# A change to a kernel

A Trainium2 kernel in Tile for eight cores. Each change is traced through the code before it is run; then its result is given, and at the end why.

## The inputs

From the reference program:

~~~python
D_MODEL = 2048
BATCH = 1
SEQ = 256
DEPTH = 2
GRID_W = 64
CTX_LEN = 256
N_MIXERS = 3
HEAD_DIM = 128
N_HEADS = D_MODEL // HEAD_DIM
N_KV_HEADS = 4
GQA_GROUP = N_HEADS // N_KV_HEADS
Q_BLOCK = 128
ROPE_THETA = 10000.0
D_FF = -(-8 * D_MODEL // (3 * 256)) * 256
HYENA_EMB = 33
HYENA_ORDER = 64
HYENA_FAST_DECAY = 0.3
HYENA_SLOW_DECAY = 1.5
HYENA_TARGET = 1e-2
N_MOD = 6
NORM_EPS = 1e-6
F32 = jnp.float32
kernel_name = 'hybrid_hyena_shortconv_gqa_dit_trunk'
_drawn_inputs = setup_float32
def setup_float32(seed: int = 0) -> dict:
    key = jax.random.key(0)
    n_a = len(range(0, DEPTH, N_MIXERS))
    n_b = len(range(1, DEPTH, N_MIXERS))
    n_c = len(range(2, DEPTH, N_MIXERS))
    keys = iter(jax.random.split(key, 40))
    def nrm(shape, scale):
        return jax.random.normal(next(keys), shape, F32) * scale
    d, f = D_MODEL, D_FF
    qkv_cols = (N_HEADS + 2 * N_KV_HEADS) * HEAD_DIM
    return {
        'x': nrm((BATCH, SEQ, d), 1.0),
        'c': nrm((BATCH, d), 1.0),
        'ctx': nrm((BATCH, CTX_LEN, d), 1.0),
        'c_ctx': nrm((d,), 1.0),
        'norm1_g': 1.0 + nrm((DEPTH, d), 0.02),
        'norm2_g': 1.0 + nrm((DEPTH, d), 0.02),
        'w_mod': nrm((DEPTH, d, N_MOD * d), 0.5 * d ** -0.5),
        'b_mod': nrm((DEPTH, N_MOD * d), 0.02),
        'ffn_w_gate': nrm((DEPTH, d, f), d ** -0.5),
        'ffn_w_up': nrm((DEPTH, d, f), d ** -0.5),
        'ffn_w_down': nrm((DEPTH, f, d), f ** -0.5),
        'hy_w_in': nrm((n_a, d, 3 * d), d ** -0.5),
        'hy_b_in': nrm((n_a, 3 * d), 0.02),
        'hy_short_w': nrm((n_a, 3, 3 * d), 3 ** -0.5),
        'hy_short_b': nrm((n_a, 3 * d), 0.02),
        'hy_f_w1': nrm((n_a, HYENA_EMB, HYENA_ORDER), HYENA_EMB ** -0.5),
        'hy_f_b1': nrm((n_a, HYENA_ORDER), 0.1),
        'hy_f_w2': nrm((n_a, HYENA_ORDER, HYENA_ORDER), HYENA_ORDER ** -0.5),
        'hy_f_b2': nrm((n_a, HYENA_ORDER), 0.1),
        'hy_f_w3': nrm((n_a, HYENA_ORDER, HYENA_ORDER), HYENA_ORDER ** -0.5),
        'hy_f_b3': nrm((n_a, HYENA_ORDER), 0.1),
        'hy_f_w4': nrm((n_a, HYENA_ORDER, 2 * d), 0.01),
        'hy_f_freq': 1.0 + nrm((n_a, HYENA_ORDER), 0.02),
        'hy_skip': nrm((n_a, d), 1.0),
        'hy_w_out': nrm((n_a, d, d), d ** -0.5),
        'hy_b_out': nrm((n_a, d), 0.02),
        'sc_w_in': nrm((n_b, d, 3 * d), d ** -0.5),
        'sc_conv_w': nrm((n_b, 3, d), 3 ** -0.5),
        'sc_w_out': nrm((n_b, d, d), d ** -0.5),
        'at_w_qkv': nrm((n_c, d, qkv_cols), d ** -0.5),
        'at_q_g': 1.0 + nrm((n_c, HEAD_DIM), 0.02),
        'at_k_g': 1.0 + nrm((n_c, HEAD_DIM), 0.02),
        'at_w_o': nrm((n_c, d, d), d ** -0.5),
        'final_g': 1.0 + nrm((d,), 0.02),
    }
def setup_float32(seed=0):
    import zlib
    import numpy as np
    out = dict(_drawn_inputs(seed))
    spreads = {}
    factors = {'norm1_g': 2.882,
     'norm2_g': 6.739,
     'hy_b_in': 3.446,
     'hy_short_b': 3.93,
     'hy_f_b1': 3.921,
     'hy_f_b2': 3.534,
     'hy_f_b3': 2.883,
     'hy_f_freq': 8.0,
     'hy_b_out': 45.847,
     'final_g': 8.09}
    for name, (base, spread) in spreads.items():
        noise = np.random.default_rng([zlib.crc32(name.encode()), seed]).standard_normal(out[name].shape)
        drawn = base * np.exp(spread * noise) if base else spread * noise
        out[name] = jnp.asarray(drawn.astype(out[name].dtype))
    for name, factor in factors.items():
        out[name] = (out[name] * factor).astype(out[name].dtype)
    return out
def setup_inputs():
    return {k: jnp.asarray(v).astype(jnp.bfloat16) for k, v in setup_float32(0).items()}
~~~

## The kernel

This version passes the check below. Parts that the changes do not touch are left out, as marked.

~~~python
import math
import ml_dtypes
import numpy as np
import concourse.bass as bass
import concourse.tile as tile
from concourse import mybir
BF = mybir.dt.bfloat16
F32 = mybir.dt.float32
I32 = mybir.dt.int32
ACT = mybir.ActivationFunctionType
ALU = mybir.AluOpType
AX = mybir.AxisListType
ALL = ("core_a", "core_b", "hbm")
D = 2048
T = 256
FS = 704
EPS = 1e-6
GROUP = [list(range(8))]
V_BMOD, V_N1, V_N2, V_BIN, V_SW, V_SB, V_SKIP, V_BOUT, V_SCW, V_FG = (
    0, 12, 14, 16, 19, 28, 31, 32, 33, 36)
NV = 37
def input_shard_spec():
    return {
        "x": (None, None, ALL),
        "norm1_g": (None, ALL),
        "norm2_g": (None, ALL),
        "ffn_w_gate": (None, None, ALL),
        "ffn_w_up": (None, None, ALL),
        "ffn_w_down": (None, ALL, None),
        "hy_skip": (None, ALL),
        "hy_w_out": (None, None, ALL),
        "hy_b_out": (None, ALL),
        "sc_conv_w": (None, None, ALL),
        "sc_w_out": (None, None, ALL),
        "final_g": (ALL,),
    }
def _consts():
# ... lines 38 to 41 left out
    C = np.cos(ang)
    S = np.sin(ang)
# ... lines 44 to 58 left out
    decay = np.exp(-t * np.abs(deltas)[None, :]).astype(np.float32)
    b = lambda a: np.ascontiguousarray(a).astype(ml_dtypes.bfloat16)
    return dict(fwd=b(fwd), inv=b(inv), zT=np.ascontiguousarray(z.T), decay=b(decay),
                idb=b(np.eye(128)), idf=np.eye(128, dtype=np.float32))
def chunk(t0, n, pieces=None):
    st = n + 2 + (n % 2)
    pieces = pieces or [(t0, n)]
    return dict(t0=t0, n=n, st=st, pieces=pieces, L=2 * st + 2 * len(pieces))
def kernel(tc, ins, outs):
    nc = tc.nc
    with tc.manual_schedule(engines={mybir.EngineType.PE, mybir.EngineType.SP, mybir.EngineType.Pool}):
        _body(tc, nc, ins, outs[0])
def _body(tc, nc, ins, out):
    v_, s_, t_ = nc.vector, nc.scalar, nc.tensor
    cst = {k: nc.inline_tensor(a, name=f"c_{k}") for k, a in _consts().items()}
    pools = []
    def open_pool(cm):
        pools.append(cm)
        return cm.__enter__()
    one = open_pool(tc.sbuf_pool(name="one", bufs=1))
    wk = open_pool(tc.sbuf_pool(name="wk", bufs=2))
    w8p = open_pool(tc.sbuf_pool(name="w8p", bufs=11))
    wgp = open_pool(tc.sbuf_pool(name="wgp", bufs=1))
    pm = open_pool(tc.psum_pool(name="pm", bufs=6))
    px = open_pool(tc.psum_pool(name="px", bufs=2))
    def bank(shape=None, dt=F32):
        return pm.tile(shape or [128, 512], dt, name="mm", tag="mm")
    def misc(shape=None, dt=F32):
        return px.tile(shape or [128, 512], dt, name="ms", tag="ms")
    wdma = []
    def load(dst, src, depth=4):
        i = nc.sync.dma_start(out=dst, in_=src)
        if len(wdma) >= depth:
            tc.add_manual_dep(
                i.ins, wdma[-depth].ins.name,
                mybir.DependencyInfo(mybir.DependencyClass.Sync, mybir.DependencyReason.DATA),
                reason="throttle")
        wdma.append(i)
        return i
    pid = nc.sync.partition_id()
    def cols(ap, k):
        return ap[:, bass.ds(pid * 256 + k * D, 256)] if k is not None else ap[:, bass.ds(pid * 256, 256)]
    c_row = one.tile([16, 128], BF, name="c_row")
    s_.dma_start(out=c_row[:], in_=ins["c"].rearrange("o (k p) -> (o k) p", p=128))
    hA = w8p.tile([128, 4096], BF, name="w8", tag="w8")
    fwd = hA[:, 0:1024].rearrange("p (a f) -> p a f", a=2)
    inv = hA[:, 1024:2048].rearrange("p (a f) -> p a f", a=2)
    s_.dma_start(out=fwd, in_=cst["fwd"].rearrange("(a p) f -> p a f", p=128))
    idb = one.tile([128, 128], BF, name="idb")
    s_.dma_start(out=idb[:], in_=cst["idb"][:, :])
    vr0 = one.tile([16, 256], BF, name="vr0")
    s_.dma_start(out=vr0[V_N1:V_N1 + 2, :], in_=ins["norm1_g"][:, :])
    s_.dma_start(out=vr0[V_N2:V_N2 + 2, :], in_=ins["norm2_g"][:, :])
    hB = w8p.tile([128, 4096], BF, name="w8", tag="w8")
    x_tm = hB[:, 2048:2560].rearrange("p (a c) -> p a c", a=2)
    s_.dma_start(out=x_tm, in_=ins["x"].rearrange("o (t p) c -> p (o t) c", p=128))
    vrow = one.tile([NV - 16, 256], BF, name="vrow")
    def slot():
        return w8p.tile([128, 4096], BF, name="w8", tag="w8")
    wm, w_in, w_out, w_gu, w_dn = {}, {}, {}, {}, {}
    def load_cols(dst, src, k):
        v = dst[:].rearrange("p (kt c) -> p kt c", c=256)
        s2 = src.rearrange("(kt p) c -> p kt c", p=128)
        for h in range(4):
            sl = s2[:, 4 * h:4 * h + 4, :]
            load(v[:, 4 * h:4 * h + 4, :], sl if k is None else sl[:, :, bass.ds(pid * 256 + k * D, 256)])
        return v
    def load_mod(l, k):
        wm[l, k] = load_cols(slot(), ins["w_mod"][l], k)
    def load_in(l, k):
        w_in[l, k] = load_cols(slot(), ins["hy_w_in" if l == 0 else "sc_w_in"][0], k)
    def load_out(l):
        w_out[l] = load_cols(slot(), ins["hy_w_out" if l == 0 else "sc_w_out"][0], None)
    def load_gu(l):
        g = ins["ffn_w_gate"][l].rearrange("(kt p) c -> p kt c", p=128)
        u = ins["ffn_w_up"][l].rearrange("(kt p) c -> p kt c", p=128)
        tl = []
        for gi, (c0, w, step) in enumerate(((0, 320, 4), (320, 384, 4))):
            t = wgp.tile([128, 16, 2 * w], BF, name=f"gu{gi}", tag=f"gu{gi}")
            for h in range(0, 16, step):
                hs = slice(h, h + step)
                load(t[:, hs, 0:w], g[:, hs, c0:c0 + w])
                load(t[:, hs, w:2 * w], u[:, hs, c0:c0 + w])
            tl.append(t)
        w_gu[l] = tl
    def load_dn(l):
        src = ins["ffn_w_down"][l]
        tl = []
        for m in range(3):
            w = slot()[:].rearrange("p (a c) -> p a c", a=2)
            tl.append(w)
            if m == 2:
                v_.memset(w[0:64, 1, :], 0.0)
            for a in range(2):
                kt = 2 * m + a
                if kt < 5:
                    r0 = kt * 128 if kt < 2 else kt * 128 + 64
                    for hh in range(2):
                        cs = slice(hh * 1024, hh * 1024 + 1024)
                        load(w[:, a, cs], src[r0:r0 + 128, cs])
                else:
                    load(w[64:128, a, :], src[256:320, :])
        w_dn[l] = tl
    hC, hD = slot(), slot()
    for w in (hC, hD):
        v_.memset(w[:, 0:2], 0.0)
# ... lines 165 to 170 left out
    KA = hB[:, 0:1024].rearrange("p (a f) -> p a f", a=2)
    KB = hB[:, 1024:2048].rearrange("p (a f) -> p a f", a=2)
# ... lines 173 to 179 left out
    fw1 = one.tile([33, 64], BF, name="fw1")
    g_.dma_start(out=fw1[:], in_=ins["hy_f_w1"][0])
    g_.dma_start(out=zT, in_=cst["zT"][:, :])
    fv_row = one.tile([4, 64], BF, name="fv_row")
    fw23 = one.tile([64, 2, 64], BF, name="fw23")
# ... lines 185 to 188 left out
    idf = one.tile([128, 128], F32, name="idf")
    def vr(i, n):
        return vrow[i - 16:i - 16 + n, :]
    s_.dma_start(out=vr(V_SKIP, 1), in_=ins["hy_skip"][:, :])
    s_.dma_start(out=vr(V_BOUT, 1), in_=ins["hy_b_out"][:, :])
    s_.dma_start(out=vr(V_SCW, 3), in_=ins["sc_conv_w"][0])
    s_.dma_start(out=vr(V_FG, 1), in_=ins["final_g"].rearrange("(o c) -> o c", o=1))
# ... lines 196 to 227 left out
    ones_b = one.tile([128, 1], BF, name="ones_b")
    v_.memset(ones_b[:], 1.0)
    ones_f = one.tile([128, 128], F32, name="ones_f")
    v_.memset(ones_f[:], math.sqrt(D))
    sc = one.tile([128, 16], BF, name="sc")
# ... lines 233 to 235 left out
    xs = one.tile([128, 2, 256], F32, name="xs")
# ... lines 237 to 241 left out
    vc = one.tile([128, 2, NV], F32, name="vc")
    def vcol(idx, j):
        return vc[:, j, idx:idx + 1]
    md = one.tile([128, 2, 12], F32, name="md")
    def mod_mm(l, k):
        w = wm[l, k]
        p = misc()
        for j in range(2):
            for kt in range(16):
                t_.matmul(p[:, j:j + 1], w[:, kt, j * 128:(j + 1) * 128], sc[:, kt:kt + 1],
                          start=kt == 0, stop=kt == 15)
        i = l * 6 + k
        v_.tensor_tensor(md[:, :, i:i + 1], p[:, 0:2].unsqueeze(2), vc[:, :, V_BMOD + i:V_BMOD + i + 1], ALU.add)
    gg = one.tile([128, 2, 4], F32, name="gg")
    def make_g(i, l, k, vbase):
        m = l * 6 + k
        v_.scalar_tensor_tensor(gg[:, :, i:i + 1], md[:, :, m:m + 1], 1.0, vc[:, :, vbase + l:vbase + l + 1],
                                ALU.add, ALU.mult)
    mdc = lambda l, k: [md[:, j, l * 6 + k:l * 6 + k + 1] for j in range(2)]
    ggc = lambda i: [gg[:, j, i:i + 1] for j in range(2)]
    CH_IN = chunk(0, 256, [(0, 128), (128, 128)])
    CH0 = [chunk(0, 129, [(0, 128), (128, 1)]), chunk(129, 127)]
    CH1 = [chunk(0, 128), chunk(128, 128)]
    XL = 272
    buf_a = one.tile([128, 2, 8 * XL], BF, name="buf_a")
    buf_b = one.tile([128, 2, 8 * 260], BF, name="buf_b")
    r_in = buf_a[:].rearrange("p c f -> p (c f)")[:, 0:8 * 520].rearrange("p (r f) -> p r f", r=8)
    buf_c = one.tile([128, 2, 8 * XL], BF, name="buf_c")
    r_sh = one.tile([128, 8, 2], BF, name="r_sh")
    r_ya = [buf_a[:, c, :].rearrange("p (r f) -> p r f", r=8) for c in range(2)]
    r_yc = [buf_c[:, c, :].rearrange("p (r f) -> p r f", r=8) for c in range(2)]
    r_yl = [r_ya, r_yc]
    r_z = [buf_b[:, c, :].rearrange("p (r f) -> p r f", r=8) for c in range(2)]
    def gather(cc, i, dst, src):
        inc = cc.remote_dma_broadcast_einops(dst, src, remote_sem=cc.sems[i], repeat="R p f -> S p R f")
        cc.wait_inc(cc.sems[i], inc, acquire=[dst])
    def scatter(cc, i, dst, src):
        inc = cc.remote_dma_broadcast_einops(dst, src, remote_sem=cc.sems[i], rearrange="R p S f -> S p R f")
        cc.wait_inc(cc.sems[i], inc, acquire=[dst])
    def send_x(x, g, sh, ch):
        n, st, t0, L = ch["n"], ch["st"], ch["t0"], ch["L"]
        snd = wk.tile([128, 530], BF, name="snd", tag="snd")
        sq = wk.tile([128, 2, 256], BF, name="sq", tag="sq")
        v_.memset(snd[:, 0:L].rearrange("p (a b) -> p a b", b=2)[:, st:, :], 0.0)
        for j in range(2):
            v_.memset(snd[:, j * st + n:(j + 1) * st], 0.0)
            if sh is not None:
                v_.tensor_copy(snd[:, j * st + n:j * st + n + 1], sh[j])
        for j in range(2):
            s_.activation(sq[:, j, 0:n], x[:, j, t0:t0 + n], ACT.Square)
            v_.tensor_scalar(snd[:, j * st:j * st + n], x[:, j, t0:t0 + n], g[j], None, ALU.mult)
        return snd, sq
    def send_ss(cc, i, dst, snd, sq, ch, L=None):
        st, t0, L = ch["st"], ch["t0"], L or ch["L"]
        for q, (a, m) in enumerate(ch["pieces"]):
            p = misc()
            for j in range(2):
                t_.matmul(p[0:m, 0:1], sq[:, j, a - t0:a - t0 + m], ones_b[:], start=j == 0, stop=j == 1)
            o = 2 * st + 2 * q
            v_.tensor_copy(snd[0:m, o:o + 2].bitcast(F32), p[0:m, 0:1])
        gather(cc, i, dst[:, :, 0:L].bitcast(F32), snd[:, 0:L].bitcast(F32))
    def rstd(ssv, npc):
        rs = wk.tile([128, 2], F32, name="rs", tag="rs")
        v_.tensor_reduce(rs[:, 0:npc], ssv, AX.X, ALU.add)
        h = wk.tile([128, 2], F32, name="rsh", tag="rsh")
        v_.tensor_scalar(h[:, 0:npc], rs[:, 0:npc], D * EPS, 0.5, ALU.add, ALU.mult)
        y = wk.tile([128, 2], F32, name="rsy", tag="rsy")
        v_.tensor_scalar(y[:, 0:npc].bitcast(I32), h[:, 0:npc].bitcast(I32), -0.5, float(0x5F376908 - (1 << 22)),
                         ALU.mult, ALU.add)
        for cst_ in (1.50087896, 1.50000057):
            for q in range(npc):
                v_.scalar_tensor_tensor(rs[:, q:q + 1], y[:, q:q + 1], h[:, q:q + 1], y[:, q:q + 1], ALU.mult, ALU.mult)
            v_.scalar_tensor_tensor(y[:, 0:npc], rs[:, 0:npc], cst_, y[:, 0:npc], ALU.subtract, ALU.mult)
        return y
    def rstd_prep(dst, ch):
        st, L = ch["st"], ch["L"]
        y = rstd(dst[:, :, 2 * st:L].bitcast(F32).rearrange("p r i -> p i r"), len(ch["pieces"]))
        dgs = []
        for q, (a, m) in enumerate(ch["pieces"]):
            dg = wk.tile([128, 128], F32, name="dg", tag=f"dg{q}")
            v_.tensor_scalar(dg[0:m, 0:m], idf[0:m, 0:m], y[0:m, q:q + 1], None, ALU.mult)
            dgs.append(dg)
        return dgs
    def rstd_rows(dgs, ch):
        n = ch["n"]
        rb = wk.tile([128, 256], F32, name="rb", tag="rb")
        p = misc()
        for q, (a, m) in enumerate(ch["pieces"]):
            o = a - ch["t0"]
            t_.matmul(p[:, o:o + m], ones_f[0:m, :], dgs[q][0:m, 0:m], start=True, stop=True)
        v_.tensor_copy(rb[:, 0:n], p[:, 0:n])
        return rb
    def rhs(dst, ch, kt, extra=0):
        R, j, st = kt // 2, kt % 2, ch["st"]
        return dst[:, R, j * st:j * st + ch["n"] + extra]
    F = {}
    def filt_layer(li):
        if li == 0:
            w1f = one.tile([33, 64], F32, name="w1f")
            v_.tensor_copy(w1f[:], fw1[:])
            w23f = one.tile([64, 2, 64], F32, name="w23f")
            v_.tensor_copy(w23f[:], fw23[:])
            fv = one.tile([64, 4], F32, name="fv")
# ... lines 345 to 353 left out
        arg = wk.tile([128, 256], F32, name="arg", tag="t1")[0:64, :]
        v_.tensor_scalar(arg, p[0:64, 0:256], fv[:, li:li + 1], fv[:, 3:4], ALU.add, ALU.mult)
        kk = wk.tile([128, 256], F32, name="kk", tag="ca")[0:64, :]
# ... lines 357 to 361 left out
        else:
            F["h"] = one.tile([64, 256], BF, name="h_bf")
            s_.activation(F["h"][:], kk, ACT.Sin, scale=-6.283185)
    def filt_time():
        for tt in range(2):
            p = misc()
            t_.matmul(p[:, 0:512], F["h"][:, tt * 128:(tt + 1) * 128], fw4.rearrange("h b c -> h (b c)"),
                      start=True, stop=True)
            v_.tensor_tensor(kf[:, tt, :], p[:, 0:256], decay[:, tt, :], ALU.mult)
            v_.tensor_tensor(kb[:, tt, :], p[:, 256:512], decay[:, tt, :], ALU.mult)
            if tt == 0:
                nc.gpsimd.memset(kb[0:1, 0, :], 0.0)
            s_.activation(nkb[:, tt, :], kb[:, tt, :], ACT.Copy, scale=-1.0)
    def filt_spec(ft):
        p = misc()
        cs, ss = slice(ft * 128, (ft + 1) * 128), slice(256 + ft * 128, 256 + (ft + 1) * 128)
        for o, sl, kk in ((0, cs, kb), (256, ss, nkb)):
# ... lines 379 to 386 left out
        if ft == 0:
# ... lines 388 to 392 left out
            s_.activation(KA[0:1, 0, 256:512], p[0:1, 0:256], ACT.Copy)
    def in_tile(l, dst, ch, k, j, extra):
        p = bank()
        n = ch["n"]
        for kt in range(16):
            t_.matmul(p[:, 0:n + extra], w_in[l, k][:, kt, j * 128:(j + 1) * 128],
                      rhs(dst, ch, kt, extra), start=kt == 0, stop=kt == 15)
        return p
    H = {}
    def hy_evac(p, k, j, rb):
        bias = wk.tile([128, 2], F32, name="hbias", tag=f"hb{k}")
        v_.tensor_tensor(bias[:, 0:1], p[:, 256:257], vcol(V_BIN + k, j), ALU.add)
        hf = wk.tile([128, 258], BF, name="hf", tag=f"hf{k}")
        v_.tensor_scalar(hf[:, 0:258:257], bias[:, 0:1].to_broadcast([128, 2]), -1.0, None, ALU.mult)
        v_.scalar_tensor_tensor(bias[:, 1:2], bias[:, 0:1], wsum[:, j, k:k + 1], vcol(V_SB + k, j), ALU.mult, ALU.add)
        v_.tensor_tensor(hf[:, 1:257], p[:, 0:256], rb[:], ALU.mult)
        return hf, bias
    def hy_conv(hb, k, j):
        hf, bias = hb
        u = H["u"]
        p = bank()
        for tap in range(3):
            t_.matmul(p[:, 0:256], dconv[:, tap * 3 + k, j, :], hf[:, tap:tap + 256], start=tap == 0, stop=tap == 2)
        if k == 1:
            v_.scalar_tensor_tensor(H["vx"][:, j, :], p[:, 0:256], bias[:, 1:2], u[:, 4 + j, :], ALU.add, ALU.mult)
        else:
            s_.activation(u[:, k * 2 + j, :], p[:, 0:256], ACT.Identity, bias=bias[:, 1:2])
    def hy_T(j):
        pt = misc([128, 1024], BF)
        for tt in range(2):
            t_.transpose(pt[:, tt * 128:(tt + 1) * 128], H["vx"][:, j, tt * 128:(tt + 1) * 128], idb[:])
        s_.activation(H["uT"][:, :, j * 128:(j + 1) * 128],
                      pt[:, 0:256].rearrange("p (a b) -> p a b", b=128), ACT.Copy)
    def hy_F(ft):
        M, uT = H["M"], H["uT"]
        p = bank()
        for tt in range(2):
            t_.matmul(p[:, 0:256], fwd[:, tt, ft * 128:(ft + 1) * 128], uT[:, tt, :], start=tt == 0, stop=tt == 1)
        for tt in range(2):
            t_.matmul(p[:, 256:512], fwd[:, tt, 256 + ft * 128:256 + (ft + 1) * 128], uT[:, tt, :],
                      start=tt == 0, stop=tt == 1)
        v_.tensor_tensor(M[:, ft, 0:2, :].rearrange("p a c -> p (a c)"), p[:], KA[:, ft, :], ALU.mult)
        v_.tensor_tensor(M[:, ft, 2:4, :].rearrange("p a c -> p (a c)"), p[:], KB[:, ft, :], ALU.mult)
    def hy_inv(cc, i, c, ch):
        t0, n = ch["t0"], ch["n"]
        M = H["M"]
        z = wk.tile([128, 260], BF, name="z", tag="z")
        for j in range(2):
            p = bank()
            t_.matmul(p[:, 0:n], dskip[:, j, :], H["vx"][:, j, t0:t0 + n], start=True, stop=False)
            for ft in range(2):
                for q in (0, 3, 1, 2):
                    o = (0 if q in (0, 3) else 256) + t0
                    t_.matmul(p[:, 0:n], M[:, ft, q, j * 128:(j + 1) * 128], inv[:, ft, o:o + n],
                              start=False, stop=ft == 1 and q == 2)
            v_.tensor_tensor(z[:, j * n:(j + 1) * n], p[:, 0:n], H["u"][:, j, t0:t0 + n], ALU.mult)
        gather(cc, i, r_z[c][:, :, 0:2 * n], z[:, 0:2 * n])
    def out_j(l, c, ch, j, g):
        n, t0 = ch["n"], ch["t0"]
        p = bank()
        for kt in range(16):
            R, jj = kt // 2, kt % 2
            t_.matmul(p[:, 0:n], w_out[l][:, kt, j * 128:(j + 1) * 128],
                      r_z[c][:, R, jj * n:(jj + 1) * n], start=kt == 0, stop=kt == 15)
        v_.scalar_tensor_tensor(xs[:, j, t0:t0 + n], p[:, 0:n], g[j], xs[:, j, t0:t0 + n], ALU.mult, ALU.add)
    acts = {}
    def gu_begin(c):
        act = wk.tile([128, 6, 130], BF, name="act", tag="act")
        v_.memset(act[0:64, 5, :], 0.0)
        acts[c] = act
    def gu_mm(l, c, ch, i):
        n, dst = ch["n"], r_yl[l][c]
        e = 1 if c == 0 else 0
        p = bank()
        if i == 2:
            t = w_gu[l][0]
            for kt in range(16):
                t_.matmul(p[0:64, 0:n + e], t[:, kt, 256:320], rhs(dst, ch, kt, e), start=kt == 0, stop=kt == 15)
            for kt in range(16):
                t_.matmul(p[64:128, 0:n + e], t[:, kt, 576:640], rhs(dst, ch, kt, e), start=kt == 0, stop=kt == 15)
        else:
            t, o, w = (w_gu[l][0], i * 128, 320) if i < 2 else (w_gu[l][1], (i - 3) * 128, 384)
            for kt in range(16):
                t_.matmul(p[:, 0:n + e], t[:, kt, o:o + 128], rhs(dst, ch, kt, e), start=kt == 0, stop=kt == 15)
            for kt in range(16):
                t_.matmul(p[:, 256:256 + n + e], t[:, kt, w + o:w + o + 128], rhs(dst, ch, kt, e),
                          start=kt == 0, stop=kt == 15)
        return p
    def gu_evac(l, c, ch, i, p, rb, bias):
        n = ch["n"]
        act = acts[c]
        ai = {0: 0, 1: 1, 2: 5, 3: 2, 4: 3, 5: 4}[i]
        if i != 2:
            if c == 0:
                v_.tensor_copy(bias[:, i, :], p[:].rearrange("p (a b) -> p a b", b=256)[:, :, n])
            pg, pu, sl, so = p[:, 0:n], p[:, 256:256 + n], slice(0, 128), slice(0, 128)
            bg, bu = bias[:, i, 0:1], bias[:, i, 1:2]
        else:
            if c == 0:
                v_.tensor_copy(bias[:, i, 0:1], p[:, n:n + 1])
            sl, so = slice(0, 64), slice(64, 128)
            pg, pu = p[sl, 0:n], p[so, 0:n]
            bg, bu = bias[sl, i, 0:1], bias[so, i, 0:1]
        t1 = wk.tile([128, 130], F32, name="f1", tag="f1")
        v_.tensor_tensor(t1[sl, 0:n], pg, rb[sl, 0:n], ALU.mult)
        sg = wk.tile([128, 130], F32, name="f2", tag="f2")
        s_.activation(sg[so, 0:n], t1[sl, 0:n], ACT.Silu, bias=bg)
        t2 = wk.tile([128, 130], F32, name="f3", tag="f3")
        v_.tensor_tensor(t2[so, 0:n], pu, rb[so, 0:n], ALU.mult)
        v_.scalar_tensor_tensor(act[so, ai, 0:n], t2[so, 0:n], bu, sg[so, 0:n], ALU.add, ALU.mult)
    def dn_ch(cc, i, c, ch, mid=None):
        n, act = ch["n"], acts[c]
        snd = wk.tile([128, 2080], BF, name="dsnd", tag="dsnd")[:].rearrange("p (r f) -> p r f", r=8)
        for r in range(8):
            if mid and r in mid:
                mid[r]()
            p = bank()
            for j in range(2):
                for kt in range(6):
                    t_.matmul(p[:, j * n:(j + 1) * n], w_dn[0][kt // 2][:, kt % 2, (2 * r + j) * 128:(2 * r + j + 1) * 128],
                              act[:, kt, 0:n], start=kt == 0, stop=kt == 5)
            if r % 2 == 0:
                s_.activation(snd[:, r, 0:2 * n], p[:, 0:2 * n], ACT.Copy)
            else:
                v_.tensor_copy(snd[:, r, 0:2 * n], p[:, 0:2 * n])
        scatter(cc, i, r_z[c][:, :, 0:2 * n], snd[:, :, 0:2 * n])
    def sum_ch(c, ch, g):
        n, t0 = ch["n"], ch["t0"]
        p = bank()
        for R in range(8):
            t_.matmul(p[:, 0:2 * n], idb[:], r_z[c][:, R, 0:2 * n], start=R == 0, stop=R == 7)
        for j in range(2):
            v_.scalar_tensor_tensor(xs[:, j, t0:t0 + n], p[:, j * n:(j + 1) * n], g[j], xs[:, j, t0:t0 + n],
                                    ALU.mult, ALU.add)
    def dn_tok(cc, i, c, ch, mid=None):
        act = acts[c]
        snd = wk.tile([128, 2080], BF, name="dsnd", tag="dsnd")[:, 0:2048]
        for b in range(4):
            if b == 3 and mid:
                mid()
            p = bank()
            for kt in range(6):
                t_.matmul(p[:], act[:, kt, 0:128], w_dn[1][kt // 2][:, kt % 2, b * 512:(b + 1) * 512],
                          start=kt == 0, stop=kt == 5)
            s_.activation(snd[:, b * 512:b * 512 + 256], p[:, 0:256], ACT.Copy)
            v_.tensor_copy(snd[:, b * 512 + 256:(b + 1) * 512], p[:, 256:512])
        scatter(cc, i, r_z[c][:, :, 0:256], snd.rearrange("p (r f) -> p r f", r=8))
    def sum_tok(cc, i, c, xt, g2r, fgr):
        p = bank()
        for R in range(8):
            t_.matmul(p[:, 0:256], idb[:], r_z[c][:, R, 0:256], start=R == 0, stop=R == 7)
        t1 = wk.tile([128, 256], F32, name="o1", tag="t1")
        v_.tensor_tensor(t1[:], p[:, 0:256], g2r[:], ALU.mult)
        x2 = wk.tile([128, 256], F32, name="o2", tag="ca")
        v_.tensor_tensor(x2[:], t1[:], xt[:, c, :], ALU.add)
        snd = wk.tile([128, 530], BF, name="snd", tag="snd")
        jk = wk.tile([128, 256], F32, name="jk", tag="rb")
        s_.activation(jk[:], x2[:], ACT.Square, accum_out=snd[:, 256:258].bitcast(F32))
        v_.tensor_tensor(snd[:, 0:256], x2[:], fgr[:], ALU.mult)
        return lambda: gather(cc, i, r_ya[c][:, :, 0:258].bitcast(F32), snd[:, 0:258].bitcast(F32))
    def final_tok(c):
        dst = r_ya[c]
        y = rstd(dst[:, :, 256:258].bitcast(F32).rearrange("p r i -> p i r"), 1)
        o = buf_c[:, c, 0:2048]
        ov, sv = o.rearrange("p (r f) -> p r f", r=8), dst[:, :, 0:256]
        na = 0 if c == 0 else 2
        if na:
            s_.activation(ov[:, 8 - na:8, :], sv[:, 8 - na:8, :], ACT.Copy, scale=y[:, 0:1])
        for lo, hi, eng in ((0, 4, nc.sync), (4, 8, nc.scalar)):
            hi2 = min(hi, 8 - na)
            v_.tensor_scalar(ov[:, lo:hi2, :], sv[:, lo:hi2, :], y[:, 0:1], None, ALU.mult)
            eng.dma_start(out=out[0, c * 128:(c + 1) * 128, lo * 256:hi * 256], in_=o[:, lo * 256:hi * 256])
    def short_evac(p, k, j, c, ch, rb, q, gb, bias, xv):
        n, t0 = ch["n"], ch["t0"]
        b = bias[:, 2 * k + j, :]
        if c == 0:
            v_.tensor_copy(b, p[:, n:n + 1])
        t1 = wk.tile([128, 130], F32, name="si", tag="si")
        v_.tensor_tensor(t1[:, 0:n], p[:, 0:n], rb[:, 0:n], ALU.mult)
        if k == 2:
            s_.activation(xv[:, 0:n], t1[:, 0:n], ACT.Identity, bias=b)
        elif k == 1:
            v_.scalar_tensor_tensor(q[:, j, 1 + t0:1 + t0 + n], t1[:, 0:n], b, xv[:, 0:n], ALU.add, ALU.mult)
        else:
            s_.activation(gb[:, j, t0:t0 + n], t1[:, 0:n], ACT.Identity, bias=b)
    def short_zj(z, j, ch, q, gb):
        n, t0 = ch["n"], ch["t0"]
        a = wk.tile([128, 130], F32, name="sa", tag="sa")
        s_.activation(a[:, 0:n], q[:, j, t0:t0 + n], ACT.Copy, scale=vcol(V_SCW, j))
        b = wk.tile([128, 130], F32, name="sb2", tag="sb2")
        v_.scalar_tensor_tensor(b[:, 0:n], q[:, j, t0 + 1:t0 + 1 + n], vcol(V_SCW + 1, j), a[:, 0:n], ALU.mult, ALU.add)
        a2 = wk.tile([128, 130], F32, name="sa2", tag="sa")
        v_.scalar_tensor_tensor(a2[:, 0:n], q[:, j, t0 + 2:t0 + 2 + n], vcol(V_SCW + 2, j), b[:, 0:n], ALU.mult, ALU.add)
        v_.tensor_tensor(z[:, j * n:(j + 1) * n], a2[:, 0:n], gb[:, j, t0:t0 + n], ALU.mult)
    sq_in = wk.tile([128, 2, 256], BF, name="sq", tag="sq")
    s_.activation(sq_in[:], xs[:], ACT.Square)
    def vec_prep():
# ... lines 590 to 599 left out
        for j in range(2):
            nc.gpsimd.tensor_scalar(dskip[:, j, :], idb[:], vcol(V_SKIP, j), None, ALU.mult)
    def warm(k):
        p = misc()
        for _ in range(k):
            t_.matmul(p[:].rearrange("p (a b) -> p a b", a=4), idb[:], idb[:].unsqueeze(1).to_broadcast([128, 4, 128]),
                      start=True, stop=True)
    wsum = one.tile([128, 2, 3], F32, name="wsum")
    dskip = one.tile([128, 2, 128], BF, name="dskip")
    gbo = one.tile([128, 2], F32, name="gbo")
# ... lines 610 to 613 left out
    fb = [one.tile([128, 6, 2], F32, name=f"fb{l}") for l in range(2)]
# ... lines 615 to 620 left out
    with tc.collective(replica_groups=GROUP, sems=7, shared_outs=[buf_a[:], buf_b[:], r_sh[:]]) as cc:
        n, st = 256, CH_IN["st"]
        snd = wk.tile([128, 530], BF, name="snd", tag="snd")
# ... lines 624 to 629 left out
        ssh = wk.tile([128, 2], BF, name="ssh", tag="ssh")
# ... lines 631 to 638 left out
        dgs = rstd_prep(r_in, CH_IN)
# ... lines 640 to 672 left out
        warm(4)
        def outs_and_send(cc, l, CH, i0, gi, g1, sh, fill=None):
            out_j(l, 0, CH[0], 0, g1)
            out_j(l, 0, CH[0], 1, g1)
            s0 = send_x(xs, gi, sh, CH[0])
            if fill:
                warm(4)
                send_ss(cc, i0, r_yl[l][0], *s0, CH[0])
                fill()
                out_j(l, 1, CH[1], 0, g1)
            else:
                out_j(l, 1, CH[1], 0, g1)
                send_ss(cc, i0, r_yl[l][0], *s0, CH[0])
            out_j(l, 1, CH[1], 1, g1)
            s1 = send_x(xs, gi, None, CH[1])
            warm(4)
            send_ss(cc, i0 + 1, r_yl[l][1], *s1, CH[1])
            warm(6)
        rbk = {}
        def gu_phase(l, CH, pairs):
            rbs, pend = rbk.setdefault(l, ([None, None], [[], []]))
            for c, i in pairs:
                if i == 0:
                    pend[c] = [rstd_prep(r_yl[l][c], CH[c])]
                    gu_begin(c)
                p = gu_mm(l, c, CH[c], i)
                if i == 0:
                    pend[c].append(p)
                    continue
                if i == 1:
                    rbs[c] = rstd_rows(pend[c][0], CH[c])
                    gu_evac(l, c, CH[c], 0, pend[c][1], rbs[c], fb[l])
                gu_evac(l, c, CH[c], i, p, rbs[c], fb[l])
        outs_and_send(cc, 0, CH0, 4, ggc(1), mdc(0, 2), mdc(0, 3))
        gu_phase(0, CH0, [(0, 0)])
    with tc.collective(replica_groups=GROUP, sems=8, shared_outs=[buf_b[:], buf_c[:]]) as cc:
        gu_phase(0, CH0, [(0, 1), (1, 0), (1, 1), (0, 2), (1, 2), (0, 3), (0, 4), (0, 5), (1, 3)])
        dn_ch(cc, 0, 0, CH0[0])
        gu_phase(0, CH0, [(1, 4)])
        mod_mm(0, 5)
        gu_phase(0, CH0, [(1, 5)])
        mod_mm(1, 1)
        make_g(2, 1, 1, V_N1)
        x0s = []
        def mid():
            sum_ch(0, CH0[0], mdc(0, 5))
            x0s.append(send_x(xs, ggc(2), mdc(1, 0), CH0[0]))
        def mid2():
            send_ss(cc, 2, r_yc[0], *x0s[0], CH0[0])
        dn_ch(cc, 1, 1, CH0[1], {1: lambda: mod_mm(1, 0), 2: mid, 4: mid2})
        q = one.tile([128, 768], F32, name="q", tag="uq")[:, 0:516].rearrange("p (j n) -> p j n", j=2)
        v_.memset(q[:, :, 0:1], 0.0)
        v_.memset(q[:, :, 257:258], 0.0)
        gb = one.tile([128, 2, 256], F32, name="gb", tag="mgb")
        sbias = one.tile([128, 6, 1], F32, name="sbias")
        def short_chunk(c, hooks):
            ch = CH0[c]
            z = wk.tile([128, 260], BF, name="z", tag="z")
            dgs = rstd_prep(r_yc[c], ch)
            for j in range(2):
                xv = wk.tile([128, 130], F32, name="xv", tag="xv")
                ps = []
                for k in (2, 1, 0):
                    ps.append(in_tile(1, r_yc[c], ch, k, j, 1 - c))
                    if (j, k) in hooks:
                        hooks[j, k]()
                if j == 0:
                    rb = rstd_rows(dgs, ch)
                for k, p in zip((2, 1, 0), ps):
                    short_evac(p, k, j, c, ch, rb, q, gb, sbias, xv)
                short_zj(z, j, CH1[c], q, gb)
            nn = CH1[c]["n"]
            gather(cc, 4 + c, r_z[c][:, :, 0:2 * nn], z[:, 0:2 * nn])
        x1s = []
        def sum_b():
            sum_ch(1, CH0[1], mdc(0, 5))
            x1s.append(send_x(xs, ggc(2), None, CH0[1]))
        def send_b():
            send_ss(cc, 3, r_yc[1], *x1s[0], CH0[1])
        short_chunk(0, {(1, 2): sum_b, (1, 0): send_b})
        mod_mm(1, 2)
        warm(2)
        mod_mm(1, 4)
        make_g(3, 1, 4, V_N2)
        warm(2)
        mod_mm(1, 3)
        warm(2)
        short_chunk(1, {})
        warm(2)
        rows = []
        def gain_rows():
            mod_mm(1, 5)
            warm(2)
            for r, col in ((0, mdc(1, 5)), (1, [vcol(V_FG, j) for j in range(2)])):
                row = one.tile([128, 256], F32, name=f"row{r}")
                p = misc()
                for j in range(2):
                    dg = wk.tile([128, 128], F32, name="dg", tag=f"dg{j}")
                    v_.tensor_scalar(dg[:], idf[:], col[j], None, ALU.mult)
                    t_.matmul(p[:, j * 128:(j + 1) * 128], ones_f[:], dg[:], start=True, stop=True)
                v_.tensor_scalar(row[:], p[:, 0:256], 1.0 / math.sqrt(D) if r == 0 else 1.0, None, ALU.mult)
                rows.append(row)
                warm(2)
        outs_and_send(cc, 1, CH1, 6, ggc(3), mdc(1, 2), mdc(1, 3), gain_rows)
        gu_phase(1, CH1, [(0, 0)])
    with tc.collective(replica_groups=GROUP, sems=4, shared_outs=[buf_a[:], buf_b[:]]) as cc:
        gu_phase(1, CH1, [(0, 1), (1, 0), (1, 1), (0, 2), (1, 2)] + [(c, i) for c in range(2) for i in range(3, 6)])
        xt = one.tile([128, 2, 256], F32, name="xt", tag="uq")
        dn_tok(cc, 0, 0, CH1[0])
        for c in range(2):
            p = misc()
            for j in range(2):
                t_.transpose(p[:, j * 128:(j + 1) * 128], xs[:, j, c * 128:(c + 1) * 128], idf[:])
            v_.tensor_copy(xt[:, c, :], p[:, 0:256])
        fin = []
        dn_tok(cc, 1, 1, CH1[1], lambda: fin.append(sum_tok(cc, 2, 0, xt, *rows)))
        fin[0]()
        warm(8)
        sum_tok(cc, 3, 1, xt, *rows)()
        final_tok(0)
        final_tok(1)
    for cm in reversed(pools):
        cm.__exit__(None, None, None)
~~~

## The check

Each version is built for the chip and then run in the instruction-level simulator with its race detector on. The run must end, and the outputs must be finite and agree with the reference within bounds. A version can fail by a data race, a semaphore race, a deadlock, NaN or inf, wrong values, a read of memory that it has not written, or a refusal by the build. The simulator fills memory that was never written with NaN and refuses most reads of bytes that still belong to an earlier tile. Tile gives a tile its slot at its first write; tiles of one tag take their slots in the order in which the code first writes them, while other ready work may be reordered; a deadlock over slots is found when the kernel is built.

## Change 1, to the kernel above

~~~diff
--- before.py
+++ after.py
@@ -26,7 +26,7 @@
         "norm2_g": (None, ALL),
         "ffn_w_gate": (None, None, ALL),
         "ffn_w_up": (None, None, ALL),
-        "ffn_w_down": (None, ALL, None),
+        "ffn_w_down": (None, None, ALL),
         "hy_skip": (None, ALL),
         "hy_w_out": (None, None, ALL),
         "hy_b_out": (None, ALL),
@@ -77,7 +77,7 @@
         return cm.__enter__()
     one = open_pool(tc.sbuf_pool(name="one", bufs=1))
     wk = open_pool(tc.sbuf_pool(name="wk", bufs=2))
-    w8p = open_pool(tc.sbuf_pool(name="w8p", bufs=11))
+    w8p = open_pool(tc.sbuf_pool(name="w8p", bufs=10))
     wgp = open_pool(tc.sbuf_pool(name="wgp", bufs=1))
     pm = open_pool(tc.psum_pool(name="pm", bufs=6))
     px = open_pool(tc.psum_pool(name="px", bufs=2))
@@ -142,22 +142,20 @@
             tl.append(t)
         w_gu[l] = tl
     def load_dn(l):
-        src = ins["ffn_w_down"][l]
+        src = ins["ffn_w_down"][l].rearrange("(R f) c -> f R c", R=8)
         tl = []
         for m in range(3):
-            w = slot()[:].rearrange("p (a c) -> p a c", a=2)
+            w = slot()[:].rearrange("p (k c) -> p k c", c=256)
             tl.append(w)
-            if m == 2:
-                v_.memset(w[0:64, 1, :], 0.0)
+            if m == 1:
+                v_.memset(w[0:64, 0:8, :], 0.0)
             for a in range(2):
-                kt = 2 * m + a
-                if kt < 5:
-                    r0 = kt * 128 if kt < 2 else kt * 128 + 64
-                    for hh in range(2):
-                        cs = slice(hh * 1024, hh * 1024 + 1024)
-                        load(w[:, a, cs], src[r0:r0 + 128, cs])
+                f0 = (0, 128, 256, 320, 448, 576)[2 * m + a]
+                if f0 == 256:
+                    load(w[64:128, 0:8, :], src[256:320, :, :])
                 else:
-                    load(w[64:128, a, :], src[256:320, :])
+                    for h in range(2):
+                        load(w[:, 8 * a + 4 * h:8 * a + 4 * h + 4, :], src[f0:f0 + 128, 4 * h:4 * h + 4, :])
         w_dn[l] = tl
     hC, hD = slot(), slot()
     for w in (hC, hD):
@@ -264,19 +262,16 @@
     CH1 = [chunk(0, 128), chunk(128, 128)]
     XL = 272
     buf_a = one.tile([128, 2, 8 * XL], BF, name="buf_a")
-    buf_b = one.tile([128, 2, 8 * 260], BF, name="buf_b")
+    buf_b = one.tile([128, 2, 8 * XL], BF, name="buf_b")
+    r_act = [one.tile([128, 8, 774], BF, name=f"ract{c}") for c in range(2)]
     r_in = buf_a[:].rearrange("p c f -> p (c f)")[:, 0:8 * 520].rearrange("p (r f) -> p r f", r=8)
-    buf_c = one.tile([128, 2, 8 * XL], BF, name="buf_c")
     r_sh = one.tile([128, 8, 2], BF, name="r_sh")
     r_ya = [buf_a[:, c, :].rearrange("p (r f) -> p r f", r=8) for c in range(2)]
-    r_yc = [buf_c[:, c, :].rearrange("p (r f) -> p r f", r=8) for c in range(2)]
-    r_yl = [r_ya, r_yc]
-    r_z = [buf_b[:, c, :].rearrange("p (r f) -> p r f", r=8) for c in range(2)]
+    r_yb = [buf_b[:, c, :].rearrange("p (r f) -> p r f", r=8) for c in range(2)]
+    r_yl = [r_ya, r_yb]
+    r_zl = [r_yb, r_act]
     def gather(cc, i, dst, src):
         inc = cc.remote_dma_broadcast_einops(dst, src, remote_sem=cc.sems[i], repeat="R p f -> S p R f")
-        cc.wait_inc(cc.sems[i], inc, acquire=[dst])
-    def scatter(cc, i, dst, src):
-        inc = cc.remote_dma_broadcast_einops(dst, src, remote_sem=cc.sems[i], rearrange="R p S f -> S p R f")
         cc.wait_inc(cc.sems[i], inc, acquire=[dst])
     def send_x(x, g, sh, ch):
         n, st, t0, L = ch["n"], ch["st"], ch["t0"], ch["L"]
@@ -446,19 +441,19 @@
                     t_.matmul(p[:, 0:n], M[:, ft, q, j * 128:(j + 1) * 128], inv[:, ft, o:o + n],
                               start=False, stop=ft == 1 and q == 2)
             v_.tensor_tensor(z[:, j * n:(j + 1) * n], p[:, 0:n], H["u"][:, j, t0:t0 + n], ALU.mult)
-        gather(cc, i, r_z[c][:, :, 0:2 * n], z[:, 0:2 * n])
+        gather(cc, i, r_zl[0][c][:, :, 0:2 * n], z[:, 0:2 * n])
     def out_j(l, c, ch, j, g):
         n, t0 = ch["n"], ch["t0"]
         p = bank()
         for kt in range(16):
             R, jj = kt // 2, kt % 2
             t_.matmul(p[:, 0:n], w_out[l][:, kt, j * 128:(j + 1) * 128],
-                      r_z[c][:, R, jj * n:(jj + 1) * n], start=kt == 0, stop=kt == 15)
+                      r_zl[l][c][:, R, jj * n:(jj + 1) * n], start=kt == 0, stop=kt == 15)
         v_.scalar_tensor_tensor(xs[:, j, t0:t0 + n], p[:, 0:n], g[j], xs[:, j, t0:t0 + n], ALU.mult, ALU.add)
     acts = {}
-    def gu_begin(c):
-        act = wk.tile([128, 6, 130], BF, name="act", tag="act")
-        v_.memset(act[0:64, 5, :], 0.0)
+    def gu_begin(c, n):
+        act = wk.tile([128, 774], BF, name="act", tag="act")
+        v_.memset(act[0:64, 2 * n:3 * n], 0.0)
         acts[c] = act
     def gu_mm(l, c, ch, i):
         n, dst = ch["n"], r_yl[l][c]
@@ -481,7 +476,6 @@
     def gu_evac(l, c, ch, i, p, rb, bias):
         n = ch["n"]
         act = acts[c]
-        ai = {0: 0, 1: 1, 2: 5, 3: 2, 4: 3, 5: 4}[i]
         if i != 2:
             if c == 0:
                 v_.tensor_copy(bias[:, i, :], p[:].rearrange("p (a b) -> p a b", b=256)[:, :, n])
@@ -499,48 +493,37 @@
         s_.activation(sg[so, 0:n], t1[sl, 0:n], ACT.Silu, bias=bg)
         t2 = wk.tile([128, 130], F32, name="f3", tag="f3")
         v_.tensor_tensor(t2[so, 0:n], pu, rb[so, 0:n], ALU.mult)
-        v_.scalar_tensor_tensor(act[so, ai, 0:n], t2[so, 0:n], bu, sg[so, 0:n], ALU.add, ALU.mult)
-    def dn_ch(cc, i, c, ch, mid=None):
-        n, act = ch["n"], acts[c]
-        snd = wk.tile([128, 2080], BF, name="dsnd", tag="dsnd")[:].rearrange("p (r f) -> p r f", r=8)
-        for r in range(8):
-            if mid and r in mid:
-                mid[r]()
-            p = bank()
+        v_.scalar_tensor_tensor(act[so, i * n:(i + 1) * n], t2[so, 0:n], bu, sg[so, 0:n], ALU.add, ALU.mult)
+    def act_send(cc, i, c, ch, g0, g1):
+        n = ch["n"]
+        sl = slice(g0 * n, g1 * n)
+        gather(cc, i, r_act[c][:, :, sl], acts[c][:, sl])
+    def dn_kt(l, t, R):
+        return w_dn[l][t // 2][:, t % 2 * 8 + R, :]
+    def dn_ch(c, ch, g, hook=None):
+        n, t0 = ch["n"], ch["t0"]
+        p = [bank(), bank()]
+        for h in range(2):
             for j in range(2):
-                for kt in range(6):
-                    t_.matmul(p[:, j * n:(j + 1) * n], w_dn[0][kt // 2][:, kt % 2, (2 * r + j) * 128:(2 * r + j + 1) * 128],
-                              act[:, kt, 0:n], start=kt == 0, stop=kt == 5)
-            if r % 2 == 0:
-                s_.activation(snd[:, r, 0:2 * n], p[:, 0:2 * n], ACT.Copy)
-            else:
-                v_.tensor_copy(snd[:, r, 0:2 * n], p[:, 0:2 * n])
-        scatter(cc, i, r_z[c][:, :, 0:2 * n], snd[:, :, 0:2 * n])
-    def sum_ch(c, ch, g):
-        n, t0 = ch["n"], ch["t0"]
+                if h == 1 and j == 0 and hook:
+                    hook()
+                for t in range(3 * h, 3 * h + 3):
+                    for R in range(8):
+                        t_.matmul(p[j][:, 0:n], dn_kt(0, t, R)[:, j * 128:(j + 1) * 128],
+                                  r_act[c][:, R, t * n:(t + 1) * n], start=t + R == 0, stop=t + R == 12)
+        for j in range(2):
+            v_.scalar_tensor_tensor(xs[:, j, t0:t0 + n], p[j][:, 0:n], g[j], xs[:, j, t0:t0 + n], ALU.mult, ALU.add)
+    def dn_tok(c, ch, hook=None):
+        n = ch["n"]
         p = bank()
-        for R in range(8):
-            t_.matmul(p[:, 0:2 * n], idb[:], r_z[c][:, R, 0:2 * n], start=R == 0, stop=R == 7)
-        for j in range(2):
-            v_.scalar_tensor_tensor(xs[:, j, t0:t0 + n], p[:, j * n:(j + 1) * n], g[j], xs[:, j, t0:t0 + n],
-                                    ALU.mult, ALU.add)
-    def dn_tok(cc, i, c, ch, mid=None):
-        act = acts[c]
-        snd = wk.tile([128, 2080], BF, name="dsnd", tag="dsnd")[:, 0:2048]
-        for b in range(4):
-            if b == 3 and mid:
-                mid()
-            p = bank()
-            for kt in range(6):
-                t_.matmul(p[:], act[:, kt, 0:128], w_dn[1][kt // 2][:, kt % 2, b * 512:(b + 1) * 512],
-                          start=kt == 0, stop=kt == 5)
-            s_.activation(snd[:, b * 512:b * 512 + 256], p[:, 0:256], ACT.Copy)
-            v_.tensor_copy(snd[:, b * 512 + 256:(b + 1) * 512], p[:, 256:512])
-        scatter(cc, i, r_z[c][:, :, 0:256], snd.rearrange("p (r f) -> p r f", r=8))
-    def sum_tok(cc, i, c, xt, g2r, fgr):
-        p = bank()
-        for R in range(8):
-            t_.matmul(p[:, 0:256], idb[:], r_z[c][:, R, 0:256], start=R == 0, stop=R == 7)
+        for t in range(6):
+            if t == 3 and hook:
+                hook()
+            for R in range(8):
+                t_.matmul(p[:, 0:256], r_act[c][:, R, t * n:(t + 1) * n], dn_kt(1, t, R), start=t + R == 0,
+                          stop=t + R == 12)
+        return p
+    def res_tok(cc, i, c, p, xt, g2r, fgr):
         t1 = wk.tile([128, 256], F32, name="o1", tag="t1")
         v_.tensor_tensor(t1[:], p[:, 0:256], g2r[:], ALU.mult)
         x2 = wk.tile([128, 256], F32, name="o2", tag="ca")
@@ -549,11 +532,11 @@
         jk = wk.tile([128, 256], F32, name="jk", tag="rb")
         s_.activation(jk[:], x2[:], ACT.Square, accum_out=snd[:, 256:258].bitcast(F32))
         v_.tensor_tensor(snd[:, 0:256], x2[:], fgr[:], ALU.mult)
-        return lambda: gather(cc, i, r_ya[c][:, :, 0:258].bitcast(F32), snd[:, 0:258].bitcast(F32))
+        gather(cc, i, r_ya[c][:, :, 0:258].bitcast(F32), snd[:, 0:258].bitcast(F32))
     def final_tok(c):
         dst = r_ya[c]
         y = rstd(dst[:, :, 256:258].bitcast(F32).rearrange("p r i -> p i r"), 1)
-        o = buf_c[:, c, 0:2048]
+        o = fo[:, c * 2048:(c + 1) * 2048]
         ov, sv = o.rearrange("p (r f) -> p r f", r=8), dst[:, :, 0:256]
         na = 0 if c == 0 else 2
         if na:
@@ -694,7 +677,7 @@
             for c, i in pairs:
                 if i == 0:
                     pend[c] = [rstd_prep(r_yl[l][c], CH[c])]
-                    gu_begin(c)
+                    gu_begin(c, CH[c]["n"])
                 p = gu_mm(l, c, CH[c], i)
                 if i == 0:
                     pend[c].append(p)
@@ -705,21 +688,21 @@
                 gu_evac(l, c, CH[c], i, p, rbs[c], fb[l])
         outs_and_send(cc, 0, CH0, 4, ggc(1), mdc(0, 2), mdc(0, 3))
         gu_phase(0, CH0, [(0, 0)])
-    with tc.collective(replica_groups=GROUP, sems=8, shared_outs=[buf_b[:], buf_c[:]]) as cc:
-        gu_phase(0, CH0, [(0, 1), (1, 0), (1, 1), (0, 2), (1, 2), (0, 3), (0, 4), (0, 5), (1, 3)])
-        dn_ch(cc, 0, 0, CH0[0])
+    with tc.collective(replica_groups=GROUP, sems=8, shared_outs=[buf_b[:], r_act[0][:], r_act[1][:]]) as cc:
+        gu_phase(0, CH0, [(0, 1), (1, 0), (1, 1), (0, 2), (0, 3), (0, 4), (0, 5)])
+        act_send(cc, 0, 0, CH0[0], 0, 6)
+        gu_phase(0, CH0, [(1, 2), (1, 3)])
+        mod_mm(0, 5)
         gu_phase(0, CH0, [(1, 4)])
-        mod_mm(0, 5)
-        gu_phase(0, CH0, [(1, 5)])
         mod_mm(1, 1)
         make_g(2, 1, 1, V_N1)
-        x0s = []
-        def mid():
-            sum_ch(0, CH0[0], mdc(0, 5))
-            x0s.append(send_x(xs, ggc(2), mdc(1, 0), CH0[0]))
-        def mid2():
-            send_ss(cc, 2, r_yc[0], *x0s[0], CH0[0])
-        dn_ch(cc, 1, 1, CH0[1], {1: lambda: mod_mm(1, 0), 2: mid, 4: mid2})
+        gu_phase(0, CH0, [(1, 5)])
+        act_send(cc, 1, 1, CH0[1], 0, 6)
+        mod_mm(1, 0)
+        dn_ch(0, CH0[0], mdc(0, 5))
+        x0 = send_x(xs, ggc(2), mdc(1, 0), CH0[0])
+        dn_ch(1, CH0[1], mdc(0, 5), lambda: send_ss(cc, 2, r_yb[0], *x0, CH0[0]))
+        x1 = send_x(xs, ggc(2), None, CH0[1])
         q = one.tile([128, 768], F32, name="q", tag="uq")[:, 0:516].rearrange("p (j n) -> p j n", j=2)
         v_.memset(q[:, :, 0:1], 0.0)
         v_.memset(q[:, :, 257:258], 0.0)
@@ -728,12 +711,12 @@
         def short_chunk(c, hooks):
             ch = CH0[c]
             z = wk.tile([128, 260], BF, name="z", tag="z")
-            dgs = rstd_prep(r_yc[c], ch)
+            dgs = rstd_prep(r_yb[c], ch)
             for j in range(2):
                 xv = wk.tile([128, 130], F32, name="xv", tag="xv")
                 ps = []
                 for k in (2, 1, 0):
-                    ps.append(in_tile(1, r_yc[c], ch, k, j, 1 - c))
+                    ps.append(in_tile(1, r_yb[c], ch, k, j, 1 - c))
                     if (j, k) in hooks:
                         hooks[j, k]()
                 if j == 0:
@@ -742,14 +725,8 @@
                     short_evac(p, k, j, c, ch, rb, q, gb, sbias, xv)
                 short_zj(z, j, CH1[c], q, gb)
             nn = CH1[c]["n"]
-            gather(cc, 4 + c, r_z[c][:, :, 0:2 * nn], z[:, 0:2 * nn])
-        x1s = []
-        def sum_b():
-            sum_ch(1, CH0[1], mdc(0, 5))
-            x1s.append(send_x(xs, ggc(2), None, CH0[1]))
-        def send_b():
-            send_ss(cc, 3, r_yc[1], *x1s[0], CH0[1])
-        short_chunk(0, {(1, 2): sum_b, (1, 0): send_b})
+            gather(cc, 4 + c, r_zl[1][c][:, :, 0:2 * nn], z[:, 0:2 * nn])
+        short_chunk(0, {(0, 1): lambda: send_ss(cc, 3, r_yb[1], *x1, CH0[1])})
         mod_mm(1, 2)
         warm(2)
         mod_mm(1, 4)
@@ -775,20 +752,23 @@
                 warm(2)
         outs_and_send(cc, 1, CH1, 6, ggc(3), mdc(1, 2), mdc(1, 3), gain_rows)
         gu_phase(1, CH1, [(0, 0)])
-    with tc.collective(replica_groups=GROUP, sems=4, shared_outs=[buf_a[:], buf_b[:]]) as cc:
-        gu_phase(1, CH1, [(0, 1), (1, 0), (1, 1), (0, 2), (1, 2)] + [(c, i) for c in range(2) for i in range(3, 6)])
+    with tc.collective(replica_groups=GROUP, sems=5, shared_outs=[buf_a[:], r_act[0][:], r_act[1][:]]) as cc:
+        gu_phase(1, CH1, [(0, 1), (1, 0), (1, 1), (0, 2), (0, 3), (0, 4), (0, 5)])
+        act_send(cc, 0, 0, CH1[0], 0, 6)
+        gu_phase(1, CH1, [(1, 2)])
+        act_send(cc, 1, 1, CH1[1], 0, 3)
+        gu_phase(1, CH1, [(1, 3), (1, 4), (1, 5)])
+        act_send(cc, 2, 1, CH1[1], 3, 6)
         xt = one.tile([128, 2, 256], F32, name="xt", tag="uq")
-        dn_tok(cc, 0, 0, CH1[0])
         for c in range(2):
             p = misc()
             for j in range(2):
                 t_.transpose(p[:, j * 128:(j + 1) * 128], xs[:, j, c * 128:(c + 1) * 128], idf[:])
             v_.tensor_copy(xt[:, c, :], p[:, 0:256])
-        fin = []
-        dn_tok(cc, 1, 1, CH1[1], lambda: fin.append(sum_tok(cc, 2, 0, xt, *rows)))
-        fin[0]()
-        warm(8)
-        sum_tok(cc, 3, 1, xt, *rows)()
+        fo = slot()
+        v_.memset(fo[:, 0:2], 0.0)
+        res_tok(cc, 3, 0, dn_tok(0, CH1[0]), xt, *rows)
+        res_tok(cc, 4, 1, dn_tok(1, CH1[1]), xt, *rows)
         final_tok(0)
         final_tok(1)
     for cm in reversed(pools):
~~~

### Trace

1. Hunks in order.
   - Shard spec: `ffn_w_down` is split on columns, so each core holds [5632, 256] per layer.
   - `w8p` goes from 11 to 10 buffers.
   - `load_dn`: new source view `(R f) c -> f R c`, slots viewed as 16 blocks of 256, memset moved to m == 1.
   - Buffers: `buf_c` and `scatter` go, `buf_b` widens to `8 * XL`, `r_act` (two [128, 8, 774]) arrives; `r_yb` and `r_zl` replace `r_yc` and `r_z`.
   - `hy_inv`, `out_j`: take `r_zl`.
   - `gu_begin`, `gu_evac`: `act` becomes flat [128, 774], block i at i*n.
   - `act_send`, `dn_kt`, `dn_ch`, `dn_tok`, `res_tok` replace the partial-sum path; tag `dsnd` goes.
   - `final_tok` writes `fo`, a `w8` slot.
   - Second collective: shares `buf_b` and `r_act`, reorders calls. Third: 5 semaphores, shares `buf_a` and `r_act`.

2. Space, in bytes per partition. `buf_b` 8320 to 8704 is +384. `buf_c` gone is -8704. `r_act` is 2*8*774*2 = +24768. One `w8` slot is -8192. `dsnd` gone is 2*2080*2 = -8320. `act` is 2*(1548-1560) = -24 before padding. The net is about -88, so nothing grows.

3. Do weights and activations agree in feature order? `f0` is 0, 128, 256, 320, 448, 576 for t = 0..5. In `gu_mm`, i = 0, 1 are columns 0 and 128, i = 2 is 256:320, and i = 3, 4, 5 are 320, 448, 576 through the second gate tile. Since `gu_evac` now writes block i directly, block t meets rows `f0[t]`. 8*704 = 5632, so the R split of the rows is the core split of the gate columns.

4. The half block t = 2: `gu_evac` writes partitions 64:128, and `gu_begin` zeroes `act[0:64, 2 * n:3 * n]`. On the weight side m = 1, a = 0 covers blocks 0:8; `w[0:64, 0:8, :]` is zeroed and `w[64:128, 0:8, :]` gets `src[256:320]`. `dn_kt(l, 2, R)` is `w_dn[l][1][:, R, :]`, fully written. For t = 5 it is `w_dn[l][2][:, 8 + R, :]`, written by a = 1 in two pieces of four blocks. No NaN bytes enter.

5. Extents: n = 129 sends 774 columns, exactly the row; n = 127 sends 762; n = 128 sends 768. `send_ss` into `r_yb` needs L = 268 for n = 129 (st = 132), under 272. The layer-0 z needs 258 of 272, and the layer-1 z needs 256 of 774. All inside.

6. Accumulation flags: start at `t + R == 0`, only t = R = 0; stop at `t + R == 12`, only t = 5, R = 7. `dn_ch` interleaves its j groups: j = 0 t 0..2, j = 1 t 0..2, then both again. Could one group's start clear the other's written bits? The Trainium skill on PSUM says the clear covers the 2 KiB bank, and `p = [bank(), bank()]` gives each j its own bank. The hook uses `misc()`, another pool. Partial sums survive.

7. Operands: `dn_ch` takes weights [128, 128] as stationary and [128, n] as moving, giving channels by tokens. `dn_tok` takes [128, 128] activations as stationary and [128, 256] weights as moving, giving tokens by this core's 256 columns, which `res_tok` reads with one PSUM input. The odd start 129*t in bf16 is element aligned, which the SBUF page of the Trainium skill accepts.

8. Are act blocks complete before sending? In collective two, chunk 0 sends after (0, 5), and block 0 is evacuated at (0, 1). Chunk 1 sends after (1, 5). In collective three, `act_send(cc, 1, 1, CH1[1], 0, 3)` follows (1, 2), and 3:6 follows (1, 5). Disjoint columns, separate semaphores 1 and 2. Semaphore indices: collective two uses 0, 1, 2, 3, 4, 5, 6, 7 once each, of 8; collective three 0 to 4 of 5.

9. `r_act[c]` is written twice within collective two, by activations and then by z. Can a fast core's z land while a slow core still reads activations? A core's z for chunk c follows `in_tile` on `r_yb[c]`, which needs every core's y for chunk c. Each core sends that after its `dn_ch(c)` updated `xs` and `send_x` read it, so all its reads of `r_act[c]` are over.

10. `buf_b` is also written twice there: y on semaphores 2, 3 and y again on 6, 7. The second send of chunk c follows `out_j(1, c)`, which waits for z from all cores, and each z follows that core's reads of `r_yb[c]`. Between collectives, `buf_b` is listed by one and two, `r_act` by two and three, so the owner's readiness covers them. Collective three does not write `buf_b` while `gu_phase(1, ...)` still reads it.

11. PE order in collective two: all cores issue both activation sends before `dn_ch(0)`. y0 leaves in the hook of `dn_ch(1)`, y1 in hook (0, 1) of `short_chunk(0)`, after two tiles that need only y0. Every wait points to sends earlier on each core. `send_x(x0)` needs `mdc(1, 0)` and `ggc(2)`; `mod_mm(1, 0)` and `make_g(2, ...)` precede it. `mdc(0, 5)` precedes `dn_ch(0)`.

12. Slots and the SP queue. `mod_mm(1, 1)` now comes before the (1, 5) matmuls that release the second gate tile of layer 0. If `load_gu(1)` were queued before the load of mod (1, 1), the two would wait on each other. The calls that order the loads are in lines left out, so this cannot be settled; `load_gu(1)` feeds work used only after `out_j(1, ...)`. At mod (1, 0), held slots of the new order are three for `w_dn[0]` plus three modulation tiles, 6 of 10. `load_dn` still issues 11 loads, so the throttle chain keeps its length.

13. `fo = slot()` is the last `w8` tile first written, by its memset. By then only the three `w_dn[1]` slots must be live. Its two halves end at 4096. For c = 1, groups 6, 7 come from ScalarE, the rest from VectorE; for c = 0 all come from VectorE. So each output DMA reads written bytes. `fo` is bound before `final_tok(0)` runs.

14. Removed names: `sum_ch`, `sum_tok`, `scatter`, `r_yc`, `r_z` have no remaining printed use. Live `snd` tiles x0 and x1 fit the two buffers of their tag.

15. Weighing: no printed line yields a fault. The riskiest new access is the z gather into `r_act[c]`, closed by `gather(cc, 4 + c, r_zl[1][c]...)` standing after `in_tile` reads of `r_yb[c]`, themselves fed only after each `dn_ch`. The remaining doubt is a slot deadlock through the unseen load order with 10 buffers. The forecast is a pass.

Verdict before the run: it passes the check (chance of passing: 82 in 100).

### Result

The version passed the check.

## Why change 1 passed

A near version failed with a data race:

~~~text
concourse.bass_interp.WorkerRaceCondition: Worker process crashed during simulation: 1 (exit code 1), 2 (exit code 1), 3 (exit code 1), 4 (exit code 1), 5 (exit code 1), 6 (exit code 1), 7 (exit code 1), 8 (exit code 1)
Worker 1 raised bass_rust.RaceCondition: Multi-core race on ract0_344: prior op issued by core 0, current op issued by core 2 (detected on core 0)
WRITE(ract0_344) without proper synchronization with prior op READ(ract0_344) which is core 0 PE instruction #3892, but this WRITE is only synchronized with core 0 PE instructions through #3627.
[cut]
~~~

From that version to this one:

~~~diff
--- before.py
+++ after.py
@@ -533,7 +533,7 @@
         s_.activation(jk[:], x2[:], ACT.Square, accum_out=snd[:, 256:258].bitcast(F32))
         v_.tensor_tensor(snd[:, 0:256], x2[:], fgr[:], ALU.mult)
-        gather(cc, i, r_act[c][:, :, 0:258].bitcast(F32), snd[:, 0:258].bitcast(F32))
+        gather(cc, i, r_ya[c][:, :, 0:258].bitcast(F32), snd[:, 0:258].bitcast(F32))
     def final_tok(c):
-        dst = r_act[c]
+        dst = r_ya[c]
         y = rstd(dst[:, :, 256:258].bitcast(F32).rearrange("p r i -> p i r"), 1)
         o = fo[:, c * 2048:(c + 1) * 2048]
@@ -753,5 +753,5 @@
         outs_and_send(cc, 1, CH1, 6, ggc(3), mdc(1, 2), mdc(1, 3), gain_rows)
         gu_phase(1, CH1, [(0, 0)])
-    with tc.collective(replica_groups=GROUP, sems=5, shared_outs=[r_act[0][:], r_act[1][:]]) as cc:
+    with tc.collective(replica_groups=GROUP, sems=5, shared_outs=[buf_a[:], r_act[0][:], r_act[1][:]]) as cc:
         gu_phase(1, CH1, [(0, 1), (1, 0), (1, 1), (0, 2), (0, 3), (0, 4), (0, 5)])
         act_send(cc, 0, 0, CH1[0], 0, 6)
~~~

The place most easily broken is the last exchange of the third collective. `res_tok` on one core pushes into every peer as soon as its own `dn_tok(c)` is done. That `dn_tok` waited for every core's activations, which shows that the peers sent theirs, not that they finished reading `r_act[c]`. Before its own push a core waits for nothing that reports those reads.

The line that keeps it right is `gather(cc, i, r_ya[c][:, :, 0:258].bitcast(F32), ...)`, with `buf_a[:]` in `shared_outs`. The last earlier reads of `buf_a` are the layer-0 gate and up matmuls and `rstd_prep`. They feed the `act_send` calls of the second collective, and every core needs those results from all peers long before `res_tok`. Each chunk of `buf_a` is written once there.

The near version aimed the same push at `r_act[c]`. The message shows core 2 writing `ract0_344` on core 0 against core 0's PE read #3892, ordered only through #3627: a read of `dn_tok(0, CH1[0])` against chunk 0's final push, the only write to `r_act[0]` that the repair moves. The rule comes from the code and the message: a peer's data does not prove what that peer does after sending. The second reuse, z into `r_act[c]`, holds because y, sent after `dn_ch(c)`, must reach every core first.

On a chip. No chip run of this version is shown, and a pass in the simulator leaves that open.

The trace in hindsight. The forecast was right. Steps 9 and 10 decided most of it: z follows `in_tile`, which needs y from every core, sent after `dn_ch(c)`. The trace never asked where the final gather lands or who last read `buf_a`; step 1 only listed that collective three "shares `buf_a` and `r_act`", so the spot where the near version broke stayed unexamined. In step 10, "the owner's readiness covers them" rested on builder behaviour, though the exchanged data also orders those accesses. Step 12's "6 of 10" was a guess on left-out load calls; the pass settles its doubt about a slot deadlock.

To carry over. When partial-sum exchange becomes activation exchange and buffers are reused, check for each push which data from every peer proves that peer's last read of the destination is over; its having sent its own share does not.
